# A change to a kernel

A Trainium2 kernel in Tile. Each change is traced through the code before it is run; then its result is given, and at the end why.

## The inputs

From the reference program:

~~~python
D_MODEL = 1024
BATCH = 1
SEQ = 1024
DEPTH = 2
N_MIXERS = 4
GROUP_WIDTH = D_MODEL // N_MIXERS
HEAD_DIM = 64
N_GROUP_HEADS = GROUP_WIDTH // HEAD_DIM
D_FF = 4 * D_MODEL
N_MOD = 6
RMS_EPS = 1e-6
NEG_INF = -1e30
ROPE_THETA = 500000.0
ROPE_DIM = HEAD_DIM // 4
CONV_WIDTH = 3
CMP_BLOCK = 32
CMP_STRIDE = 16
CMP_HIDDEN = 2 * HEAD_DIM
SLC_BLOCK = 64
N_SLC = 16
N_INIT_BLOCKS = 1
N_LOCAL_BLOCKS = 2
FORCE_BONUS = 1e4
WINDOW = 512
Q_BLOCK = 128
N_BRANCH = 3
GLA_DK = HEAD_DIM // 2
GLA_DV = HEAD_DIM
GLA_RANK = 16
GLA_TAU = 16.0
GLA_CHUNK = 64
GMLP_CHUNK = 128
GMLP_DIM = GROUP_WIDTH // N_GROUP_HEADS
SPLIT_SIZES = (
    GROUP_WIDTH, GROUP_WIDTH, GROUP_WIDTH,
    GROUP_WIDTH, 2 * N_BRANCH * HEAD_DIM, N_BRANCH * N_GROUP_HEADS,
    N_GROUP_HEADS * GLA_DK, N_GROUP_HEADS * GLA_DK,
    N_GROUP_HEADS * GLA_DV, N_GROUP_HEADS * GLA_DV, GLA_RANK,
    GROUP_WIDTH, GROUP_WIDTH,
)
D_IN_PROJ = sum(SPLIT_SIZES)
kernel_name = 'hybrid_parallel_group_block'
def setup_inputs(seed: int = 0) -> dict:
    key = jax.random.key(seed)
    ks = jax.random.split(key, 20)
    nrm = lambda k, shape, s: jax.random.normal(k, shape, jnp.float32) * s
    positions = (jax.random.randint(ks[2], (BATCH, 1), 0, SEQ, dtype=jnp.int32)
                 + jnp.arange(SEQ, dtype=jnp.int32)[None, :])
    return {
        'x': nrm(ks[0], (BATCH, SEQ, D_MODEL), 1.0),
        'c': nrm(ks[1], (BATCH, D_MODEL), 1.0),
        'positions': positions,
        'w_in': nrm(ks[3], (DEPTH, D_MODEL, D_IN_PROJ), D_MODEL ** -0.5),
        'conv_w': nrm(ks[4], (DEPTH, CONV_WIDTH, GROUP_WIDTH), CONV_WIDTH ** -0.5),
        'cmp_pos': nrm(ks[5], (DEPTH, 2, CMP_BLOCK, HEAD_DIM), 0.1),
        'cmp_w1': nrm(ks[6], (DEPTH, 2, CMP_BLOCK * HEAD_DIM, CMP_HIDDEN), (CMP_BLOCK * HEAD_DIM) ** -0.5),
        'cmp_w2': nrm(ks[7], (DEPTH, 2, CMP_HIDDEN, HEAD_DIM), CMP_HIDDEN ** -0.5),
        'gla_gate_w2': nrm(ks[8], (DEPTH, GLA_RANK, N_GROUP_HEADS * GLA_DK), GLA_RANK ** -0.5),
        'gla_gate_b': nrm(ks[9], (DEPTH, N_GROUP_HEADS * GLA_DK), 0.1),
        'gmlp_ws': nrm(ks[10], (DEPTH, N_GROUP_HEADS, GMLP_CHUNK, GMLP_CHUNK), 0.5 * GMLP_CHUNK ** -0.5),
        'gmlp_b': 1.0 + nrm(ks[11], (DEPTH, N_GROUP_HEADS, GMLP_CHUNK), 0.1),
        'grp_gain': 1.0 + nrm(ks[12], (DEPTH, D_MODEL), 0.1),
        'w_o': nrm(ks[13], (DEPTH, D_MODEL, D_MODEL), D_MODEL ** -0.5),
        'norm_g': 1.0 + nrm(ks[14], (DEPTH, 4, D_MODEL), 0.1),
        'w_mod': nrm(ks[15], (DEPTH, D_MODEL, N_MOD * D_MODEL), D_MODEL ** -0.5),
        'b_mod': nrm(ks[16], (DEPTH, N_MOD * D_MODEL), 0.02),
        'w_up': nrm(ks[17], (DEPTH, D_MODEL, D_FF), D_MODEL ** -0.5),
        'w_down': nrm(ks[18], (DEPTH, D_FF, D_MODEL), D_FF ** -0.5),
    }
def setup_inputs(seed=0):
    import zlib
    import numpy as np
    out = dict(_drawn_inputs(seed))
    spreads = {}
    factors = {'cmp_pos': 3.356}
    for name, (base, spread) in spreads.items():
        noise = np.random.default_rng([zlib.crc32(name.encode()), seed]).standard_normal(out[name].shape)
        drawn = base * np.exp(spread * noise) if base else spread * noise
        out[name] = __import__('jax').numpy.asarray(drawn.astype(out[name].dtype))
    for name, factor in factors.items():
        out[name] = (out[name] * factor).astype(out[name].dtype)
    return out
~~~

## The kernel

This version passes the check below. Parts that the changes do not touch are left out, as marked.

~~~python
from contextlib import ExitStack
import concourse.bass as bass
import concourse.tile as tile
from concourse import mybir
from concourse._compat import with_exitstack
F32 = mybir.dt.float32
F32R = mybir.dt.float32r
I32 = mybir.dt.int32
AF = mybir.ActivationFunctionType
ALU = mybir.AluOpType
AX = mybir.AxisListType.X
PSUM = bass.MemoryType.PSUM
DRAM = bass.MemoryType.DRAM
DEPTH = 2
T = 512
LATER11 = 6000
LATER = {(0, 0): 0, (0, 1): 800, (1, 0): 800, (1, 1): LATER11}
TT = ("mm", "mm", "t")
NEG = -1e30
EPS = 1e-6
G = 4
NGRP = 32 // G
SHUF = list(range(8, 16)) + list(range(8)) + list(range(16, 32))
TWO_PI = 6.283185307179586
MAGIC = 12582912.0
SIN_C = [1.0 / 6227020800, -1.0 / 39916800, 1.0 / 362880, -1.0 / 5040, 1.0 / 120, -1.0 / 6]
COS_C = [1.0 / 479001600, -1.0 / 3628800, 1.0 / 40320, -1.0 / 720, 1.0 / 24, -1.0 / 2]
# ... lines 28 to 31 left out
def trunk_kernel(ctx, tc, xT, c, pos, freq, sel, w_in, conv_w, cmp_pos, cmp_w1, cmp_w2,
                 gla_w2, gla_b, gmlp_ws, gmlp_b, gains, w_o, norm_g, w_mod, b_mod,
                 w_up, w_down, out):
    nc = tc.nc
    ctx.enter_context(tc.block(schedule_with_timeline_sim=True))
    V, A, P, PE = nc.vector, nc.scalar, nc.gpsimd, nc.tensor
    dma = nc.sync.dma_start
    def pool(name, bufs=1, **k):
        return ctx.enter_context(tc.tile_pool(name=name, bufs=bufs, **k))
    def region(name, side="left"):
        return tc.tile_pool(name=name, bufs=1, reuse_waits="tile", side=side)
# ... lines 43 to 47 left out
    def ps(tag, shape=(128, 512)):
        return psum.tile(list(shape), F32, name="ps_" + tag, tag=tag,
                         bufs={"mm": 2, "ff": 2, "s": 2, "t": 1, "pv": 1}[tag])
    def nt():
        return work.tile([128, T], F32, name="nt", tag="nt", bufs=3)
    def otile():
        return work.tile([128, T], F32, name="of", tag="of", bufs=6)
    def htile():
        return hp.tile([128, T], F32R, name="h", tag="h", bufs=32)
    A.preload_act_table_set("natural_log_exp_and_others")
    ident = const.tile([128, 128], F32, name="ident")
    ones = const.tile([128, 128], F32, name="ones")
    bones = const.tile([128, 128], F32, name="bones")
    tri = const.tile([128, 128], F32, name="tri")
    cm = const.tile([128, 512], F32, name="cm")
    fm = const.tile([128, 128], F32, name="fm")
    cmpm = const.tile([128, 88], F32, name="cmpm")
    eps = const.tile([128, 1], F32, name="eps")
    V.memset(eps, EPS)
    V.memset(ones, 1.0)
    P.affine_select(out=ident, in_=ones, pattern=[[1, 128]], compare_op=ALU.is_equal,
                    fill=0.0, base=0, channel_multiplier=-1)
# ... lines 70 to 72 left out
    P.affine_select(out=tri, in_=bones, pattern=[[1, 128]], compare_op=ALU.is_ge,
                    fill=0.0, base=0, channel_multiplier=-1)
    V.memset(cm, 0.0)
    P.affine_select(out=fm, in_=cm[:, 0:128], pattern=[[1, 128]], compare_op=ALU.is_gt,
                    fill=NEG, base=0, channel_multiplier=-1)
    P.affine_select(out=cmpm, in_=cm[:, 0:88], pattern=[[-16, 88]], compare_op=ALU.is_ge,
                    fill=NEG, base=881, channel_multiplier=1)
    P.affine_select(out=cm[:, 384:512], in_=cm[:, 384:512], pattern=[[-1, 128]],
                    compare_op=ALU.is_ge, fill=NEG, base=0, channel_multiplier=1)
    par = []
    for l in range(DEPTH):
        d = {}
        for name, shape in (("ng", [128, 4, 8]), ("bmod", [128, 48]), ("conv", [128, 3, 2]),
                            ("gain", [128, 8]), ("mod", [128, 6, 8]),
                            ("A1", [128, 8]), ("G1", [128, 8]), ("A2", [128, 8]), ("G2", [128, 8])):
            d[name] = const.tile(shape, F32, name=f"{name}{l}")
        par.append(d)
    def load_params(l, names, load=dma):
        src = {"ng": norm_g, "bmod": b_mod, "conv": conv_w, "gain": gains}
        for n in names:
            load(out=par[l][n], in_=src[n][l])
    KS = const.tile([128, 1024], F32R, name="KS")
    KW = const.tile([128, 1024], F32R, name="KW")
    VS = const.tile([128, 8, 128], F32R, name="VS")
    VW = const.tile([128, 8, 128], F32R, name="VW")
    KC = const.tile([128, 2, 64], F32, name="KC")
    VC = const.tile([64, 128], F32R, name="VC")
    conv_halo = const.tile([128, 2, 2], F32, name="conv_halo")
    cmp_halo = const.tile([128, 2, 16], F32, name="cmp_halo")
    posb = [const.tile([128, 2, 1], F32, name=f"posb{l}") for l in range(DEPTH)]
    sel4 = const.tile([128, 32], F32, name="sel4")
    V.tensor_tensor(out=sel4, in0=ident[:, 0:32], in1=ident[:, 32:64], op=ALU.add)
    for q in (2, 3):
        V.tensor_tensor(out=sel4, in0=sel4, in1=ident[:, 32 * q:32 * q + 32], op=ALU.add)
    st_carry = const.tile([128, 64], F32, name="st_carry")
    V.memset(KC, 0.0)
    def sub(out, a, b):
        V.tensor_tensor(out=out, in0=a, in1=b, op=ALU.subtract)
    def mul(out, a, b, eng=V):
        eng.tensor_tensor(out=out, in0=a, in1=b, op=ALU.mult)
    def add(out, a, b, eng=V):
        eng.tensor_tensor(out=out, in0=a, in1=b, op=ALU.add)
    def stt(out, a, s, b, op0, op1):
        V.scalar_tensor_tensor(out=out, in0=a, scalar=s, in1=b, op0=op0, op1=op1)
    def load(tile, src):
        dma(out=tile, in_=src)
        return tile
    def logsig(out, x, tmp):
        A.activation(tmp, x, AF.Abs)
        A.activation(tmp, tmp, AF.Exp, scale=-1.0)
        A.activation(tmp, tmp, AF.Ln, bias=1.0)
        stt(out, x, 0.0, tmp, ALU.min, ALU.subtract)
    RAWB = {"a": 3, "f": 5, "b": 3}
    HLB = {"a": 4, "f": 6, "b": 4}
    lane_pool = {"a": work}
    def wraw(lane, src, shape):
        raw = lane_pool[lane].tile(shape, F32, name="raw_" + lane, tag="raw_" + lane, bufs=RAWB[lane])
        dma(out=raw, in_=src)
        return raw
    def wtile(lane, shape):
        return lane_pool[lane].tile(shape, F32R, name="w_" + lane, tag="w_" + lane, bufs=HLB[lane])
    def wunit(lane, src, shape):
        raw = wraw(lane, src, shape)
        hi = wtile(lane, shape)
        A.copy(hi, raw)
        lo = wtile(lane, shape)
        sub(lo, raw, hi.bitcast(F32))
        return hi, lo
    beside = {}
    def mm3(ps_ap, wh, wl, xh, xl, start, stop):
        PE.matmul(ps_ap, wh, xh, start=start, stop=False)
        PE.matmul(ps_ap, wh, xl, start=False, stop=False)
        PE.matmul(ps_ap, wl, xh, start=False, stop=stop)
    def gemm(ps_ap, lane, src, h, order=(0, 1, 2, 3, 4, 5, 6, 7)):
        for kh in (order[0] // 4, order[4] // 4):
            hi, lo = wunit(lane, src[:, 4 * kh:4 * kh + 4, :], [128, 4, 128])
            if lane in beside:
                next(beside[lane], None)
            for kk in order:
                if kk // 4 == kh:
                    k = kk % 4
                    mm3(ps_ap, hi[:, k, :], lo[:, k, :], h[kk][0], h[kk][1],
                        kk == order[0], kk == order[7])
    def rms_R(tiles, inv_n, pt="t", cs=slice(0, T), mk=nt):
        acc = mk()[:, cs]
        A.activation(acc, tiles[0][:, cs], AF.Square)
        for t in tiles[1:]:
            sq = mk()[:, cs]
            A.activation(sq, t[:, cs], AF.Square)
            add(acc, acc, sq)
        p = ps(pt)[:, cs]
        with tc.high_priority(offset=400):
            PE.matmul(p, ones, acc, start=True, stop=True)
            return rstd(p, inv_n, mk()[:, cs])
    def rstd(p, inv_n, R):
        A.activation(R, p, AF.Ln, bias=eps, scale=inv_n)
        A.activation(R, R, AF.Exp, scale=-0.5)
        return R
    def make_h(xt, R, Ac, shc):
        h = []
        for k in range(8):
            t = nt()
            stt(t, xt[k], Ac[:, k:k + 1], R, ALU.mult, ALU.mult)
            hi, lo = htile(), htile()
            A.activation(hi, t, AF.Identity, bias=shc[:, k:k + 1])
            stt(lo, t, shc[:, k:k + 1], hi.bitcast(F32), ALU.add, ALU.subtract)
            h.append((hi, lo))
        return h
    def group_out(y, pt, gain):
        R = rms_R(y, 1.0 / 256, pt)
        for k in range(2):
            stt(y[k], y[k], gain[:, k:k + 1], R, ALU.mult, ALU.mult)
        return y
    def split(t):
        hi, lo = htile(), htile()
        A.copy(hi, t)
        sub(lo, t, hi.bitcast(F32))
        return hi, lo
    def residual(y, Gc, R, xo, xnew, cs=slice(0, T)):
        for k in range(8):
            yk = y[k][:, cs]
            stt(yk, yk, Gc[:, k:k + 1], R, ALU.mult, ALU.mult)
            add(yk, yk, xo(k)[:, cs])
            dma(out=xnew[:, k, cs], in_=yk)
    cond = const.tile([128, 1024], F32, name="cond")
    def mod_dot(l, j, k, mk, acc):
        raw = mk(w_mod[l, 8 * j + k], [128, 1024])
        V.tensor_tensor_reduce(out=raw, in0=raw, in1=cond, scale=1.0, scalar=0.0,
                               op0=ALU.mult, op1=ALU.add, accum_out=acc)
    def mod_half(l, j, k, mk):
        mp = work.tile([128, 2], F32, name="mp", tag="mp", bufs=4)
        for kh in range(2):
            raw = mk(w_mod[l, 8 * j + k, :, kh * T:kh * T + T], [128, T])
            V.tensor_tensor_reduce(out=raw, in0=raw, in1=cond[:, kh * T:kh * T + T], scale=1.0, scalar=0.0,
                                   op0=ALU.mult, op1=ALU.add, accum_out=mp[:, kh:kh + 1])
        stt(par[l]["mod"][:, j, k:k + 1], mp[:, 0:1], mp[:, 1:2], par[l]["bmod"][:, 8 * j + k:8 * j + k + 1],
            ALU.add, ALU.add)
    def mod_scale(l, j, ks):
        d = par[l]
        m = d["mod"][:, j, ks]
        if j in (1, 4):
            stt(d["A1" if j == 1 else "A2"][:, ks], m, 1.0, d["ng"][:, 0 if j == 1 else 2, ks],
                ALU.add, ALU.mult)
        if j in (2, 5):
            mul(d["G1" if j == 2 else "G2"][:, ks], m, d["ng"][:, 1 if j == 2 else 3, ks])
    EARLY = (10, 17, 18, 19, 20, 21)
    def start():
        d = par[0]
        early = {}
        with region("kw", "right") as kw, region("rp") as rp, region("su") as su:
            def mk(src, shape):
                t = su.tile(shape, F32, name="mw", tag="mw", bufs=6)
                dma(out=t, in_=src)
                return t
            def wload(n):
                raw = kw.tile([128, 4, 128], F32, name="raw_k", tag="raw_k", bufs=6)
                dma(out=raw, in_=w_in[0, n, :, 0:4, :])
                return raw
            def wlate(n):
                raw = hp.tile([128, 4, 128], F32, name="w_r", tag="h", bufs=32)
                dma(out=raw, in_=w_in[0, n, :, 4:8, :])
                return raw
            def wsplit(raw):
                hi, lo = (hp.tile([128, 4, 128], F32R, name="w_k", tag="h", bufs=32) for _ in range(2))
                A.copy(hi, raw)
                sub(lo, raw, hi.bitcast(F32))
                return hi, lo
            def mload(k):
                return [mk(w_mod[0, 8 * j + k], [128, 1024]) for j in (0, 1)]
            halves = [slice(hf * T, hf * T + T) for hf in range(2)]
            for c_ in halves:
                dma(out=cond[:, c_], in_=c[:, c_].to_broadcast([128, T]))
# ... lines 245 to 252 left out
            for c_ in halves:
                t1, t2 = (su.tile([128, T], F32, name="ct", tag="ct", bufs=4) for _ in range(2))
# ... lines 255 to 262 left out
            R = rstd(p, 1.0 / 1024, su.tile([128, T], F32, name="R0"))
            bm = d["bmod"].rearrange("p (j k) -> p j k", k=8)
            hs = []
            for k in range(8):
                ma = work.tile([128, 2, 1], F32, name="ma", tag="ma", bufs=4)
# ... lines 268 to 270 left out
                add(d["mod"][:, 0:2, k:k + 1], ma, bm[:, 0:2, k:k + 1])
                mod_scale(0, 1, slice(k, k + 1))
                if k + 3 < 8:
                    mws[k + 3] = mload(k + 3)
                mul(xt[k], xt[k], R)
                t = su.tile([128, T], F32, name="ct", tag="ct", bufs=4)
                A.activation(t, xt[k], AF.Identity, scale=d["A1"][:, k:k + 1], bias=d["mod"][:, 0, k:k + 1])
                hs.append(split(t))
                for i, n in enumerate(EARLY):
                    if k == 0:
                        early[n] = ps(("mm", "mm", "ff", "ff", "s", "s")[i])
                    if k < 4:
                        PE.matmul(early[n], raws[i][:, k, :], t, start=k == 0, stop=False)
                    else:
                        hi, lo = late[i]
                        mm3(early[n], hi[:, k - 4, :], lo[:, k - 4, :], hs[k][0], hs[k][1], False, k == 7)
                if k == 1:
                    late = [wsplit(r) for r in late]
            rope_tables(rp, *small)
        load_params(0, ("conv", "gain"), P.dma_start)
        load_params(1, ("ng", "bmod", "conv", "gain"), P.dma_start)
        return hs, early
    def mods_now(l, js, lane):
        for j in js:
            for k in range(8):
                mod_half(l, j, k, lambda src, shape: wraw(lane, src, shape))
                if k == 7:
                    mod_scale(l, j, slice(0, 8))
                yield
    def mods_steps(todo, skip):
        for _ in range(skip):
            yield
        for l, j in todo:
            for k in range(8):
                mod_half(l, j, k, lambda src, shape: wraw("f", src, shape))
                if k == 7:
                    mod_scale(l, j, slice(0, 8))
                yield
    cosd = dram.tile([2, 128, T], F32, name="cosd")
    sind = dram.tile([2, 128, T], F32, name="sind")
    def rope_loads(rp):
        fr = rp.tile([128, 1, 8], F32, name="fr")
        P.dma_start(out=fr, in_=freq.unsqueeze(0).to_broadcast([128, 1, 8]))
        sl = rp.tile([17, 256], F32, name="sl")
        P.dma_start(out=sl, in_=sel)
        pi = rp.tile([128, 8, 1], I32, name="pi")
        P.dma_start(out=pi, in_=pos.unsqueeze(2))
        return fr, sl, pi
    def rope_tables(rp, fr, sl, pi):
        if True:
            def tk(n):
                return rp.tile([128, 8, 8], F32, name=n)
            pf = rp.tile([128, 8, 1], F32, name="pf")
# ... lines 324 to 339 left out
            sc = rp.tile([128, 8, 17], F32, name="sc")
# ... lines 341 to 357 left out
    def conv_part(l, hf, h, rg, lane, st_):
        d = par[l]
        y = []
        for k in range(2):
            p = ps("mm")
            gemm(p, lane, w_in[l, CONV0 + 3 * k], h)
            ah = rg.tile([128, T], F32, name="ah", tag="ah", bufs=2)
            A.copy(ah, p)
            p = ps("mm")
            gemm(p, lane, w_in[l, CONV0 + 3 * k + 1], h)
            z = rg.tile([128, T + 2], F32, name="z", tag="z", bufs=2)
# ... lines 369 to 380 left out
            p = ps("mm")
# ... lines 382 to 385 left out
    def gmlp_part(l, hf, h, rg, lane, st_):
        d = par[l]
        wsT = rg.tile([128, 4, 128], F32, name="wsT")
        dma(out=wsT, in_=gmlp_ws[l])
        P.affine_select(out=wsT, in_=wsT, pattern=[[0, 4], [1, 128]], compare_op=ALU.is_ge,
                        fill=0.0, base=0, channel_multiplier=-1)
        bg = rg.tile([128, 2, 128], F32, name="bg")
        for g in range(4):
            r0 = 64 * (g % 2)
            dma(out=bg[r0:r0 + 64, g // 2, :], in_=gmlp_b[l, g:g + 1].to_broadcast([64, 128]))
        us = []
        xms = []
        for k in range(2):
            p = ps("mm")
            gemm(p, lane, w_in[l, GMLP0 + k], h)
            vf = rg.tile([128, T], F32, name="vf", tag="gv", bufs=3)
            A.copy(vf, p)
            vt = ps(st_[1], (128, 8, 64))
            for j in range(4):
                PE.transpose(vt[:, 2 * j:2 * j + 2, :], vf[:, 128 * j:128 * j + 128], ident)
            mean = rg.tile([128, 8, 1], F32, name="mean", bufs=2)
            V.reduce_sum(out=mean, in_=vt, axis=AX)
            V.tensor_scalar(out=mean, in0=mean, scalar1=1.0 / 64, scalar2=None, op0=ALU.mult)
            xm = rg.tile([128, 8, 64], F32, name="xm", tag="gx", bufs=2)
            sub(xm, vt, mean.to_broadcast([128, 8, 64]))
            sq = rg.tile([128, 8, 64], F32, name="sq", tag="gv", bufs=3)
            A.activation(sq, xm, AF.Square)
            var = rg.tile([128, 8, 1], F32, name="var", bufs=2)
# ... lines 414 to 419 left out
        for k in range(2):
            mx = ps(st_[0], (128, 4, 128))
            for j in range(4):
                for g in range(2):
                    PE.matmul(mx[64 * g:64 * g + 64, j, :], xms[k][:, 2 * j + g, :],
                              wsT[:, 2 * k + g, :], start=True, stop=True)
            t2 = otile()
            add(t2.rearrange("p (j t) -> p j t", j=4), mx, bg[:, k:k + 1, :].to_broadcast([128, 4, 128]))
            p = ps("mm")
            gemm(p, lane, w_in[l, GMLP0 + 2 + k], h)
            mul(t2, t2, p)
            y.append(t2)
        return group_out(y, st_[1], d["gain"][:, 6:8])
    def gate_part(l, hf, h, gr, rg, lane, early={}):
        p = early.get(GLA0)
        if p is None:
            p = ps("mm")
            gemm(p, lane, w_in[l, GLA0], h)
        lrT = rg.tile([32, T], F32, name="lrT")
        V.memset(lrT, 1.0)
        A.copy(lrT[0:16], p[0:16])
        gates = gr.tile([128, 4, 12], F32, name="gates")
        gtmp = gr.tile([128, 4, 12], F32, name="gtmp")
        gs = nt()
        A.copy(gs[0:64], p[0:64])
        gp = ps("t", (128, 4, 64))
        for j in range(4):
            PE.transpose(gp[:, j, :], gs[0:64, 128 * j:128 * j + 128], ident[0:64, 0:64])
        logsig(gates, gp[:, :, 32:44], gtmp)
        A.activation(gates, gates, AF.Exp)
        return gates, lrT
    def gla_part(l, hf, h, rg, lane, st_, lrT):
        d = par[l]
        def gt(shape=(128, T)):
            return rg.tile(list(shape), F32, name="g", tag="g", bufs=10)
        def inproj(k):
            p = ps("mm")
            gemm(p, lane, w_in[l, GLA0 + k], h)
            return p
        w2g = rg.tile([17, 128], F32, name="w2g")
        dma(out=w2g[0:16], in_=gla_w2[l])
        dma(out=w2g[16:17], in_=gla_b[l:l + 1])
        z = ps(st_[0], (128, 4, 128))
        for j in range(4):
            PE.matmul(z[:, j, :], lrT[0:17, 128 * j:128 * j + 128], w2g, start=True, stop=True)
        la, tmp = gt((128, 4, 128)), gt((128, 4, 128))
        logsig(la, z, tmp)
        bp = ps(st_[0], (128, 4, 128))
        for j in range(4):
            PE.matmul(bp[:, j, :], la[:, j, :], tri, start=True, stop=True)
        b = gt((128, 8, 64))
        A.copy(b, bp.rearrange("p j t -> p (j t)").rearrange("p (n t) -> p n t", n=8))
        dec = rg.tile([128, 8, 1], F32, name="dec")
        A.activation(dec, b[:, :, 63:64], AF.Exp, scale=1.0 / 16)
        d1 = gt((128, 8, 64))
        sub(d1, b, b[:, :, 32:33].to_broadcast([128, 8, 64]))
        p = inproj(1)
        lq = gt()
        A.activation(lq, p, AF.Copy, scale=32.0 ** -0.5)
        p = inproj(2)
        lk = gt()
        A.copy(lk, p)
        q1 = gt()
        A.activation(q1, d1.rearrange("p n t -> p (n t)"), AF.Exp, scale=1.0 / 16)
        k1 = gt()
        A.activation(k1, d1.rearrange("p n t -> p (n t)"), AF.Exp, scale=-1.0 / 16)
        mul(k1, k1, lk)
        sub(d1, b[:, :, 63:64].to_broadcast([128, 8, 64]), b)
        k3 = d1.rearrange("p n t -> p (n t)")
        A.activation(k3, k3, AF.Exp, scale=1.0 / 16)
        mul(k3, k3, lk)
        mul(q1, q1, lq)
        q2 = b.rearrange("p n t -> p (n t)")
        A.activation(q2, q2, AF.Exp, scale=1.0 / 16)
        mul(q2, q2, lq)
        kt = ps(st_[1], (128, 4, 128))
        for j in range(4):
            PE.transpose(kt[:, j, :], k3[:, 128 * j:128 * j + 128], ident)
        k3t = gt((128, 4, 128))
        A.copy(k3t, kt)
        vtm = [gt((128, 4, 128)) for _ in range(2)]
        for k in range(2):
            p = inproj(3 + k)
            vf = otile()
            A.copy(vf, p)
            vt = ps(st_[1], (128, 4, 128))
            for j in range(4):
                PE.transpose(vt[:, j, :], vf[:, 128 * j:128 * j + 128], ident)
            A.copy(vtm[k], vt)
        kv = gt((128, 8, 64))
        for r in range(2):
            kp = ps(st_[1], (128, 4, 64))
            for j in range(4):
                for hh in range(4):
                    PE.matmul(kp[32 * hh:32 * hh + 32, j, :],
                              k3t[64 * r:64 * r + 64, j, 32 * hh:32 * hh + 32],
                              vtm[hh // 2][64 * r:64 * r + 64, j, 64 * (hh % 2):64 * (hh % 2) + 64],
                              start=True, stop=True, tile_position=(64 * r, 32 * hh))
            A.copy(kv.rearrange("p (j r) t -> p j r t", r=2)[:, :, r, :], kp)
        st = rg.tile([128, 9, 64], F32, name="st")
        if hf == 0:
            V.memset(st[:, 0, :], 0.0)
        else:
            V.tensor_copy(st[:, 0, :], st_carry)
        for n in range(8):
            stt(st[:, n + 1, :], st[:, n, :], dec[:, n, :], kv[:, n, :], ALU.mult, ALU.add)
        if hf == 0:
            V.tensor_copy(st_carry, st[:, 8, :])
        sgs = []
        for k in range(2):
            p = inproj(5 + k)
            gk, tmp2 = gt(), gt()
            logsig(gk, p, tmp2)
            A.activation(gk, gk, AF.Exp)
            mul(gk, gk, p)
            sgs.append(gk)
        osb = [q1, k1]
        qx = gt((128, 4, 128))
        sb = gt((128, 2, 2, 128))
        am = gt((128, 4, 128))
        for buf in (qx, sb, am):
            P.memset(buf, 0.0)
        for j in range(4):
            for hh in range(4):
                r0 = 32 * hh
                V.tensor_copy(qx[r0:r0 + 32, hh, :], q1[r0:r0 + 32, 128 * j:128 * j + 128])
                V.tensor_copy(sb[r0:r0 + 32, :, hh // 2, 64 * (hh % 2):64 * (hh % 2) + 64],
                              st[r0:r0 + 32, 2 * j:2 * j + 2, :])
            att = ps(st_[0], (128, 4, 128))
            PE.matmul(att, k1[:, 128 * j:128 * j + 128], qx, start=True, stop=True)
            for r in range(2):
                rs = slice(64 * r, 64 * r + 64)
                A.copy(am[rs, :, rs], att[rs, :, rs])
            P.affine_select(out=am, in_=am, pattern=[[0, 4], [1, 128]], compare_op=ALU.is_ge,
                            fill=0.0, base=0, channel_multiplier=-1)
            o = ps(st_[2], (128, 2, 128))
            for k in range(2):
                for hh in (2 * k, 2 * k + 1):
                    r0 = 64 * (hh % 2)
                    PE.matmul(o[r0:r0 + 64, k, :], vtm[k][:, j, r0:r0 + 64], am[:, hh, :],
                              start=True, stop=False)
                for r in range(2):
                    PE.matmul(o[:, k, 64 * r:64 * r + 64], sb[:, r, k, :],
                              q2[:, 128 * j + 64 * r:128 * j + 64 * r + 64],
                              start=False, stop=(r == 1))
            for k in range(2):
                A.copy(osb[k][:, 128 * j:128 * j + 128], o[:, k, :])
        y = []
        for k in range(2):
            sq = otile()
            A.activation(sq, osb[k], AF.Square)
            p = ps(st_[1])
            PE.matmul(p, bones, sq, start=True, stop=True)
            A.activation(sq, p, AF.Ln, bias=eps, scale=1.0 / 64)
            A.activation(sq, sq, AF.Exp, scale=-0.5)
            mul(sq, sq, osb[k])
            mul(sq, sq, sgs[k])
            y.append(sq)
        return group_out(y, st_[1], d["gain"][:, 4:6])
    def nsa_part(l, hf, h, rg, gates, early={}):
        d = par[l]
        ns = 32 * (hf + 1)
        def pt(shape=(128, T)):
            return rg.tile(list(shape), F32, name="p", tag="P", bufs=3)
        def bt(shape=(128, T)):
            return hp.tile(list(shape), F32, name="bp", tag="h", bufs=32)
        def small(shape=(128, 4, 2)):
            return rg.tile(list(shape), F32, name="sm", tag="sm", bufs=16)
        def inproj(k):
            p = early.get(NSA0 + k)
            if p is None:
                p = ps("mm")
                gemm(p, "a", w_in[l, NSA0 + k], h)
            return p
        w2c = wraw("a", cmp_w2[l], [128, 2, 64])
        p = inproj(0)
        kvt = rg.tile([128, 2, 528], F32, name="kvt")
# ... lines 597 to 606 left out
        cos, sin = (rg.tile([128, T], F32, name="cs", tag="q", bufs=4) for _ in range(2))
        dma(out=cos, in_=cosd[hf])
        dma(out=sin, in_=sind[hf])
        def rope(dst, src):
            sw, u = pt(), pt()
            V.stream_shuffle(out=sw, in_=src, mask=SHUF)
            mul(sw, sw, sin, eng=P)
            mul(u, src, cos, eng=P)
            add(dst, sw, u)
        p = inproj(1)
        ks = pt()
        A.copy(ks, p)
        rope(ks, ks)
        tk = slice(hf * T, hf * T + T)
        V.tensor_copy(KS[0:64, tk], ks[0:64])
        sub(KS[64:128, tk], ks[0:64], KS[0:64, tk].bitcast(F32))
# ... lines 623 to 628 left out
        for j in range(4):
            PE.transpose(vt[:, j, :], vf[:, 128 * j:128 * j + 128], ident)
        js = slice(4 * hf, 4 * hf + 4)
        for dst, c0 in ((VS, 0), (VW, 64)):
            A.copy(dst[:, js, 0:64], vt[:, :, c0:c0 + 64])
            sub(dst[:, js, 64:128], vt[:, :, c0:c0 + 64], dst[:, js, 0:64].bitcast(F32))
        qs = rg.tile([128, 2, T], F32, name="qs")
        qr = rg.tile([128, 2, T], F32, name="qr")
# ... lines 637 to 640 left out
        CT = "pv" if (l, hf) == (0, 0) else "mm"
        def compress():
# ... lines 643 to 649 left out
            def partial(col):
                hid = ps(CT, (128, 2, 128))
                for jj in range(2):
                    for i in range(16):
                        c = i % 4
                        PE.matmul(hid[32 * c:32 * c + 32, jj, :], col(jj, i), ws[4 * jj + i // 4][:, i % 4, :],
                                  start=i < 4, stop=i >= 12, tile_position=(0, 32 * c))
                hs = pt((128, 2, 128))
                A.copy(hs, hid)
                return hs
            if hf == 0:
                pos2 = pt((128, 2, 64))
                V.memset(pos2, 0.0)
                for jj in range(2):
                    rows = slice(64 * jj, 64 * jj + 64)
                    dma(out=pos2[0:64, jj, 0:32], in_=cmp_pos[l, rows, :])
                    dma(out=pos2[64:128, jj, 0:31], in_=cmp_pos[l, rows, 1:32])
                hb = partial(lambda jj, i: pos2[:, jj, 2 * i:2 * i + 32])
                pb = ps(CT, (128, 2, 2))
                for jj in range(2):
                    PE.matmul(pb[:, jj, :], hb[:, jj, :], sel4[:, 0:2], start=True, stop=True)
                A.copy(posb[l], pb[:, :, 0:1])
            hx = partial(lambda jj, i: k5[:, jj, i // 8:i // 8 + 32, 2 * (i % 8)])
            hp_ = ps(CT, (128, 2, 32))
            for jj in range(2):
                PE.matmul(hp_[:, jj, :], hx[:, jj, :], sel4, start=True, stop=True)
            hs = pt((128, 2, 32))
            add(hs, hp_, posb[l].to_broadcast([128, 2, 32]))
            act = pt((128, 2, 32))
            logsig(act, hs, pt((128, 2, 32)))
            A.activation(act, act, AF.Exp)
            mul(hs, hs, act)
            kc = ps(CT, (128, 2, 64))
            for r in range(2):
                PE.matmul(kc[64 * r:64 * r + 64, 0, 0:32], w2c[:, 0, :], hs[:, 0, :],
                          start=True, stop=True)
            for r in range(2):
                rs = slice(64 * r, 64 * r + 64)
                A.copy(KC[rs, r, 32 * hf:32 * hf + 32], kc[rs, 0, 0:32])
            vc = ps(CT, (128, 64))
            hr = slice(32 * hf, 32 * hf + 32)
            PE.matmul(vc[hr, :], hs[:, 1, :], w2c[:, 1, :], start=True, stop=True,
                      tile_position=(0, 32 * hf))
            A.copy(VC[hr, 0:64], vc[hr, :])
            sub(VC[hr, 64:128], vc[hr, :], VC[hr, 0:64].bitcast(F32))
        compress()
        yN = qs
        for j in range(4):
            i = 4 * hf + j
            tj = slice(128 * j, 128 * j + 128)
            qh = rg.tile([128, 4, 128], F32R, name="qh", tag="q", bufs=4)
            ql = rg.tile([128, 4, 128], F32R, name="ql", tag="q", bufs=4)
            for r in range(2):
                rs = slice(64 * r, 64 * r + 64)
                hv = qh.rearrange("p (k r) t -> p k r t", r=2)[:, :, r, :]
                lv = ql.rearrange("p (k r) t -> p k r t", r=2)[:, :, r, :]
                ro = slice(64 - 64 * r, 128 - 64 * r)
                V.tensor_copy(hv[rs], qr[rs, :, tj])
                sub(lv[rs], qr[rs, :, tj], hv[rs].bitcast(F32))
                for v in (hv, lv):
                    dma(out=v[ro].bitcast(F32), in_=v[rs].bitcast(F32))
            pv = ps("pv", (128, 4, 128))
            first = [True]
            tt = [0]
            TG = ("t",) if (l, hf) == (0, 0) else TT
            def attend(cols, kn, vst, last, h0=0, nh=4):
                tt[0] += 1
                tp = ps(TG[tt[0] % len(TG)], (128, nh, 128))
                for hh in range(nh):
                    PE.transpose(tp[0:kn, hh, :], cols(h0 + hh), ident)
                th = wtile("a", [128, nh, 128])
                A.copy(th[0:kn], tp[0:kn])
                tl = wtile("a", [128, nh, 128])
                sub(tl[0:kn], tp[0:kn], th[0:kn].bitcast(F32))
                PE.matmul(pv[:, h0:h0 + nh, :], vst, th[0:kn], start=first[0], stop=False)
                PE.matmul(pv[:, h0:h0 + nh, :], vst, tl[0:kn], start=False, stop=last)
                first[0] = False
            def weights(L, gate, nm=None):
                nh = L.shape[1]
# ... lines 729 to 748 left out
            def gate(bi):
                return gates[:, j, :].rearrange("p (h b) -> p h b", b=3)[:, :, bi:bi + 1]
            def branch(bi, KX, VX, pieces, far, h0, nh, last):
                two = far or len(pieces) == 2
                NM, L = small((128, nh, 2)), small((128, nh, 2))
                tiles = {}
                for pi, (k0, kn) in enumerate(pieces):
                    w = 128 * kn
                    diag = k0 + kn == i + 1
                    for hh in range(nh):
                        sp = ps("s")
                        PE.matmul(sp[:, 0:w], qh[:, h0 + hh, :], KX[:, 128 * k0:128 * k0 + w],
                                  start=True, stop=False)
                        PE.matmul(sp[:, 0:w], ql[:, h0 + hh, :], KX[:, 128 * k0:128 * k0 + w],
                                  start=False, stop=True)
                        pp = bt()
                        nmh = NM[:, hh, pi:pi + 1]
# ... lines 766 to 771 left out
                        else:
                            V.reduce_max(out=nmh, in_=sp[:, 0:w], axis=AX, negate=True)
                            A.activation(pp[:, 0:w], sp[:, 0:w], AF.Exp, bias=nmh,
                                         accum_out=L[:, hh, pi:pi + 1])
                        tiles[pi, hh] = pp
                if far:
                    sp = ps("s", (128, nh, 128))
                    kx = KX[:, 128 * (i - 4):128 * (i - 3)]
                    for hh in range(nh):
                        PE.matmul(sp[:, hh, :], qh[:, h0 + hh, :], kx, start=True, stop=False)
                        PE.matmul(sp[:, hh, :], ql[:, h0 + hh, :], kx, start=False, stop=True)
                    pf = bt((128, nh, 128))
                    add(pf, sp, fm.unsqueeze(1).to_broadcast([128, nh, 128]))
                    V.reduce_max(out=NM[:, :, 1:2], in_=pf, axis=AX, negate=True)
                    for hh in range(nh):
                        A.activation(pf[:, hh, :], pf[:, hh, :], AF.Exp, bias=NM[:, hh, 1:2],
# ... lines 788 to 796 left out
                if far:
                    mul(pf, pf, s[:, :, 1:2].to_broadcast([128, nh, 128]))
                    attend(lambda hh: pf[:, hh - h0, :], 128, VX[:, i - 4, :], False, h0, nh)
                for pi, (k0, kn) in enumerate(pieces):
                    for kk in range(kn):
                        attend(lambda hh: tiles[pi, hh - h0][:, 128 * kk:128 * kk + 128], 128,
                               VX[:, k0 + kk, :], last and k0 + kk == i, h0, nh)
            if i < 4:
                branch(1, KS, VS, [(0, i + 1)], False, 0, 4, False)
            else:
                branch(1, KS, VS, [(0, 4), (4, i - 3)], False, 0, 4, False)
            branch(2, KW, VW, [(max(0, i - 3), min(i + 1, 4))], i >= 4, 0, 4, False)
            sp = ps("s", (128, 4, 64))
            for k in range(2):
                PE.matmul(sp[:, 2 * k:2 * k + 2, 0:ns], qs[:, k, tj], KC[:, :, 0:ns],
                          start=True, stop=True)
            pc = pt((128, 4, 64))
            add(pc[:, :, 0:ns], sp[:, :, 0:ns], cmpm[:, 56 - 8 * i:56 - 8 * i + ns].unsqueeze(1).to_broadcast([128, 4, ns]))
            V.memset(pc[:, :, 0:1], NEG)
            nm = small((128, 4, 1))
            V.reduce_max(out=nm, in_=pc[:, :, 0:ns], axis=AX, negate=True)
            V.tensor_scalar(out=nm, in0=nm, scalar1=-0.1 * NEG, scalar2=None, op0=ALU.min)
            L = small()
            for hh in range(4):
                A.activation(pc[:, hh, 0:ns], pc[:, hh, 0:ns], AF.Exp, bias=nm[:, hh, :],
                             accum_out=L[:, hh, 0:1])
            V.tensor_scalar(out=L[:, :, 0:1], in0=L[:, :, 0:1], scalar1=1e-30, scalar2=None, op0=ALU.max)
            s = weights(L, gate(0))
            mul(pc[:, :, 0:ns], pc[:, :, 0:ns], s[:, :, 0:1].to_broadcast([128, 4, ns]))
            attend(lambda hh: pc[:, hh, 0:ns], ns, VC[0:ns, :], True)
            for r in range(2):
                yr = yN[64 * r:64 * r + 64, :, tj]
                pr = pv.rearrange("p (k r) t -> p k r t", r=2)[:, :, r, :]
                A.copy(yr, pr[0:64])
                add(yr, pr[64:128], yr)
        return [yN[:, 0, :], yN[:, 1, :]]
    xa = [dram.tile([2, 128, 8, T], F32, name=f"xa{l}") for l in range(DEPTH)]
    xb = dram.tile([2, 128, 8, T], F32, name="xb")
    h2 = {}
    def ytile():
        return work.tile([128, T], F32, name="y", tag="y", bufs=8)
    def norm(l, hf, xt):
        d = par[l]
        R = rms_R(xt, 1.0 / 1024)
        return make_h(xt, R, d["A1"], d["mod"][:, 0, :])
    def mix(l, hf, h, between=None, early={}):
        d = par[l]
        gain = d["gain"]
        with ExitStack() as es:
            gr = es.enter_context(region("gates"))
            if l == 0 and hf == 0:
                sx = ("ff", "ff", "ff")
                with wbs:
                    beside["b"] = mods_now(0, (2, 4, 3), "b")
                    with region("gl", "right") as rg:
                        gates, lrT = gate_part(l, hf, h, gr, rg, "a", early)
                        yn = nsa_part(l, hf, h, es.enter_context(region("ns")), gates, early)
                        ol = gla_part(l, hf, h, rg, "b", sx, lrT)
                    with region("cv", "right") as rg, region("gm", "right") as rg2:
                        og = gmlp_part(l, hf, h, rg2, "b", sx)
                        oc = conv_part(l, hf, h, rg, "b", sx)
                    for _ in beside.pop("b"):
                        pass
            else:
                sx = ("s", "t", "pv")
                with region("cv") as rg, region("gm") as rg2:
                    oc = conv_part(l, hf, h, rg, "a", sx)
                    og = gmlp_part(l, hf, h, rg2, "a", sx)
                with region("gl") as rg:
                    gates, lrT = gate_part(l, hf, h, gr, rg, "a")
                    ol = gla_part(l, hf, h, rg, "a", sx, lrT)
                yn = nsa_part(l, hf, h, es.enter_context(region("ns")), gates)
            on = group_out(yn, "t", gain[:, 2:4])
            outs = [split(t) for t in oc + og + ol + on]
        res = None
        opening = (l, hf) == (0, 0)
        with region("wo", "right" if opening else "left") as rg:
            y = []
            for o in range(8):
                p = ps("mm")
                gemm(p, "a", w_o[l, o], outs, (6, 7, 4, 5, 2, 3, 0, 1) if opening else range(8))
                yo = rg.tile([128, T], F32, name="yo", tag="yo", bufs=8)
                A.copy(yo, p)
                y.append(yo)
            if between is not None:
                res = between()
            with tc.high_priority(offset=-LATER[l, hf]):
                R = rms_R(y, 1.0 / 1024)
                residual(y, d["G1"], R,
                         lambda k: load(rg.tile([128, T], F32, name="xo", tag="xo", bufs=8 if opening else 4),
                                        (xT[hf] if l == 0 else xb[hf])[:, k, :]), xa[l][hf])
                R = rms_R(y, 1.0 / 1024)
                h2[hf] = make_h(y, R, d["A2"], d["mod"][:, 3, :])
        if opening:
            lane_pool["f"] = pool("ff", side="right")
        return res
    def ff(l, hf, todo=()):
        if not todo:
            return ff_body(l, hf, None)
        steps = mods_steps(todo, 5 if hf == 0 else 20)
        y = ff_body(l, hf, lambda: next(steps, None))
        assert next(steps, 0) == 0
        return y
    def ff_body(l, hf, step):
        d = par[l]
        h = h2[hf]
        y = [None] * 8
        hid = {}
        ffp = lane_pool["f"]
        def up(n):
            p = ps("ff")
            gemm(p, "f", w_up[l, n], h)
            r = ffp.tile([128, T], F32, name="r", tag="r", bufs=1)
            A.activation(r, p, AF.Relu)
            A.activation(r, r, AF.Square)
            hi = ffp.tile([128, T], F32R, name="hid", tag="hid", bufs=8)
            A.copy(hi, r)
            lo = ffp.tile([128, T], F32R, name="hid", tag="hid", bufs=8)
            sub(lo, r, hi.bitcast(F32))
            hid[n] = (hi, lo)
            if step:
                step()
        def wlast(n):
            raw = wraw("f", w_down[l, NGRP - 1, n], [128, G, 128])
            hi, lo = (hp.tile([128, G, 128], F32R, name="wl", tag="h", bufs=32) for _ in range(2))
            A.copy(hi, raw)
            sub(lo, raw, hi.bitcast(F32))
            return hi, lo
        def down(g, cs=slice(0, T), ws=None, yo=None):
            for n in range(8):
                hi, lo = ws[n] if ws else wunit("f", w_down[l, g, n], [128, G, 128])
                p = ps("ff")[:, cs]
                for k in range(G):
                    xh, xl = hid[G * g + k]
                    mm3(p, hi[:, k, :], lo[:, k, :], xh[:, cs], xl[:, cs], k == 0, k == G - 1)
                if g == 0:
                    y[n] = ytile()
                    A.copy(y[n], p)
                else:
                    yn = yo() if yo else y[n]
                    add(yn[:, cs], y[n][:, cs], p)
                    y[n] = yn
                if step and n % 2:
                    step()
        last = (l, hf) == (DEPTH - 1, 1)
        parts = [slice(0, T // 2), slice(T // 2, T)] if last else [slice(0, T)]
        def spare():
            return hp.tile([128, T], F32, name="sp", tag="h", bufs=32)
        xo = [load(spare(), xa[l][hf][:, k, :]) for k in range(8)] if last else None
        def finish(cs, R, xo, o):
            residual(y, d["G2"], R, xo, o, cs)
        for n in range(G):
            up(n)
# ... lines 950 to 956 left out
        if last:
            for cs in parts:
                down(NGRP - 1, cs, ws)
            Rs = [rms_R(y, 1.0 / 1024, cs=cs, mk=spare) for cs in parts]
            for cs, R in zip(parts, Rs):
                finish(cs, R, lambda k: xo[k], out[hf])
            return None
        with region("fin") as rg:
            down(NGRP - 1, yo=None if l else lambda: rg.tile([128, T], F32, name="yf", tag="yf", bufs=8))
            R = rms_R(y, 1.0 / 1024)
            finish(slice(0, T), R,
                   lambda k: load(rg.tile([128, T], F32, name="xo", tag="xo", bufs=4) if l == 0 else spare(),
# ... lines 969 to 971 left out
    def load_x(hf):
        xt = []
        for k in range(8):
            t = ytile()
            dma(out=t, in_=xT[hf, :, k, :])
            xt.append(t)
        return xt
    wbs = ExitStack()
    lane_pool["b"] = wbs.enter_context(region("wb", "right"))
    h, early = start()
    xt = load_x(1)
    h = mix(0, 0, h, lambda: norm(0, 1, xt), early)
    mix(0, 1, h)
    h = ff(0, 0, ((0, 5), (1, 1), (1, 0), (1, 2), (1, 4), (1, 3)))
    mix(1, 0, h)
    h = ff(0, 1, ((1, 5),))
    mix(1, 1, h)
    ff(1, 0)
    ff(1, 1)
def _columns():
    o = dict(a_h=0, a_b=256, a_c=512, q=768, k_cmp=1024, v_cmp=1088, k_slc=1152, v_slc=1216,
# ... lines 993 to 1014 left out
def _lay(inputs):
    import numpy as np
    g = {k: np.asarray(v) for k, v in inputs.items()}
    D = DEPTH
# ... lines 1019 to 1051 left out
def kernel(**inputs):
# ... lines 1053 to 1059 left out
    for name, a in _lay(inputs).items():
        a = _np.ascontiguousarray(a)
        arrays[f"in_{name}_dram"] = a
        args.append(nc.dram_tensor(f"in_{name}_dram", a.shape, _mybir.dt.from_np(a.dtype), kind="ExternalInput").ap())
    args.append(nc.dram_tensor("out_0_dram", (2, 128, 8, 512), F32, kind="ExternalOutput").ap())
# ... lines 1065 to 1070 left out
~~~

## The check

Each version is built for the chip and then run in the instruction-level simulator with its race detector on. The run must end, and the outputs must be finite and agree with the reference within bounds. A version can fail by a data race, a semaphore race, a deadlock, NaN or inf, wrong values, a read of memory that it has not written, or a refusal by the build. The simulator fills memory that was never written with NaN and refuses most reads of bytes that still belong to an earlier tile. Tile gives a tile its slot at its first write; tiles of one tag take their slots in the order in which the code first writes them, while other ready work may be reordered; a deadlock over slots is found when the kernel is built.

## Change 1, to the kernel above

~~~diff
--- before.py
+++ after.py
@@ -533,20 +533,16 @@
             A.activation(gk, gk, AF.Exp)
             mul(gk, gk, p)
             sgs.append(gk)
-        osb = [q1, k1]
-        qx = gt((128, 4, 128))
-        sb = gt((128, 2, 2, 128))
+        osb = [lq, lk]
         am = gt((128, 4, 128))
-        for buf in (qx, sb, am):
-            P.memset(buf, 0.0)
+        P.memset(am, 0.0)
         for j in range(4):
+            cs = slice(128 * j, 128 * j + 128)
+            att = ps(st_[0], (128, 4, 128))
             for hh in range(4):
-                r0 = 32 * hh
-                V.tensor_copy(qx[r0:r0 + 32, hh, :], q1[r0:r0 + 32, 128 * j:128 * j + 128])
-                V.tensor_copy(sb[r0:r0 + 32, :, hh // 2, 64 * (hh % 2):64 * (hh % 2) + 64],
-                              st[r0:r0 + 32, 2 * j:2 * j + 2, :])
-            att = ps(st_[0], (128, 4, 128))
-            PE.matmul(att, k1[:, 128 * j:128 * j + 128], qx, start=True, stop=True)
+                hs = slice(32 * hh, 32 * hh + 32)
+                PE.matmul(att[:, hh, :], k1[hs, cs], q1[hs, cs], start=True, stop=True,
+                          tile_position=(32 * hh, 0))
             for r in range(2):
                 rs = slice(64 * r, 64 * r + 64)
                 A.copy(am[rs, :, rs], att[rs, :, rs])
@@ -559,11 +555,14 @@
                     PE.matmul(o[r0:r0 + 64, k, :], vtm[k][:, j, r0:r0 + 64], am[:, hh, :],
                               start=True, stop=False)
                 for r in range(2):
-                    PE.matmul(o[:, k, 64 * r:64 * r + 64], sb[:, r, k, :],
-                              q2[:, 128 * j + 64 * r:128 * j + 64 * r + 64],
-                              start=False, stop=(r == 1))
+                    for hh in (2 * k, 2 * k + 1):
+                        r0 = 64 * (hh % 2)
+                        hs = slice(32 * hh, 32 * hh + 32)
+                        PE.matmul(o[r0:r0 + 64, k, 64 * r:64 * r + 64], st[hs, 2 * j + r, :],
+                                  q2[hs, 128 * j + 64 * r:128 * j + 64 * r + 64],
+                                  start=False, stop=(r == 1), tile_position=(32 * hh, r0))
             for k in range(2):
-                A.copy(osb[k][:, 128 * j:128 * j + 128], o[:, k, :])
+                A.copy(osb[k][:, cs], o[:, k, :])
         y = []
         for k in range(2):
             sq = otile()
~~~

### Trace

1. The diff, hunk by hunk.
 - `osb = [lq, lk]` replaces `[q1, k1]`. `qx` and `sb` go, so tag `g` (10 slots) has two fewer tiles, and `P.memset` now covers only `am`.
 - The `V.tensor_copy` calls into `qx` and `sb` are removed. `att` (PSUM tag `st_[0]`) becomes four matmuls with K=32 at `tile_position=(32 * hh, 0)`, each into `att[:, hh, :]`.
 - The state matmuls into `o` (tag `st_[2]`) become eight per j, with K=32 and 64 output partitions, at `(32 * hh, r0)`. They read `st` directly.
 - The evacuation writes `osb[k][:, cs]`.

2. Slots of tag `g`. Does holding `lq` and `lk` to the end exhaust the 10 slots?
 - The first writes in order are la, tmp, b, d1, lq, lk, q1, k1, k3t, vtm0, vtm1, kv, gk0, tmp2, gk1, tmp2, am.
 - At kv the live tiles are b, lq, lk, q1, k1, k3t, vtm0, vtm1 and kv, which is 9; la, tmp and d1 have had their last reads.
 - gk0 takes d1's place, since k3 was last read by the `kt` transposes. The first tmp2 takes k3t's place after the kp matmuls.
 - gk1 takes the first tmp2's place. The second tmp2 takes kv's place after the eight `stt` calls that build `st`.
 - am takes the second tmp2's place. The live set is then b, lq, lk, q1, k1, vtm0, vtm1, gk0, gk1 and am: exactly 10. Every release comes from earlier code that does not wait on the new tile, so no cycle forms.

3. `osb` contents. Does writing `lq` and `lk` destroy a later read?
 - `lq` is last read by `mul(q1, q1, lq)` and `mul(q2, q2, lq)`. `lk` is last read by `mul(k1, k1, lk)` and `mul(k3, k3, lk)`. All four precede the loop, and Tile tracks the write after read.
 - j=0 writes columns 0:128, j=1 writes 128:256 and j=3 writes 384:512, so all 512 columns are written before `A.activation(sq, osb[k], AF.Square)`. Meanwhile `q1` and `k1` stay intact for later j. This closes.

4. Arithmetic of `att`.
 - The old product had `qx[r0:r0+32, hh, :]` nonzero only on head hh's rows, with zeros elsewhere from the memset. Column block hh was therefore the sum over rows 32hh to 32hh+31 of k1 times q1.
 - The new matmul contracts exactly those rows: lhsT `k1[hs, cs]` is [32,128], rhs `q1[hs, cs]` is [32,128], and the output is [128,128]. The values are equal.
 - Row start 0/32/64/96 matches the operand's start partition, and output partition 0 matches column 0. The Trainium skill's tensor engine page gives (32i, 0) as a legal position for K=32.

5. Arithmetic of `o`.
 - The old `sb[r0:r0+32, r, hh // 2, 64 * (hh % 2):...]` held head hh's state in output rows 64(hh%2) to +64. The new call reads `st[hs, 2 * j + r, :]` straight into `o[r0:r0+64, k, ...]`, which is the same head and the same rows.
 - j=0 uses state slices 0 and 1; j=3 uses 6 and 7, within the nine. All were written by the initial copy or memset and by the `stt` loop.
 - For hh=3 the position is (96, 64), the output starts at partition 64, and the operands start at partition 96. The operands agree with the position.

6. Accumulation bits in `o`. Can one start erase another group?
 - For k=0 the starts go to partitions 0:64 and 64:128, which are different quadrants. The four accumulating matmuls follow.
 - Only after that does k=1 issue its starts, which clear the bank's bits. The k=0 sums are complete by then, and k=1 writes columns 128:256. No partial sum is lost. In `att` each start is a complete sum on its own columns, so clearing bits there costs nothing.

7. Removed waits. Dropping `qx` and `sb` removes the Vector-to-PE dependencies for the copies. The new matmuls read `q1` and `st`, whose Vector writes Tile still orders ahead of PE. No reader loses its producer.

8. PSUM placement of the four `att` writes. Are they ordered with one another?
 - `att` is [128, 4, 128] in fp32: 4 × 128 × 4 = 2048 bytes per partition, exactly one bank.
 - hh=0 writes bytes 0:512 from row tile 0. hh=1 writes 512:1024 from row tile 32, hh=2 writes 1024:1536 from row tile 64, and hh=3 writes 1536:2048 from row tile 96. Each covers all 128 partitions, so all four quadrants.
 - The matmuls are consecutive on PE with no semaphore between them, and they occupy disjoint row groups. The Trainium skill's tensor engine page says such row tiles run concurrently, starting about 4 ns apart; with 128 columns each, their write streams overlap.
 - The Trainium skill's PSUM page states that different row tiles cannot access the same bank at the same time, that software must synchronise them, and that two such writes into one bank × quadrant raise a collision.
 - Disjoint columns do not help, since each bank in a partition is one memory. In-order completion does not help either: it orders the ends, not the cycles of writing.

9. Does Tile add the missing order? Within one tile it serialises accesses to a bank by two different engines, but gives two TensorE instructions queue order only, and that is insufficient across row tiles of one tiling mode. Nothing in the hunk separates them, since `att` is one tile for all four heads. The printed `kp` code gives each row half its own `ps(st_[1], ...)` tile, evacuated before the next where the tag has one slot, so within one tile the row position is constant. The `partial` matmuls stay on row 0. The new `att` has neither property, so the suspicion stands.

10. The `o` matmuls.
 - For k=0, row tile 0 writes partitions 0:64 and row tile 32 writes partitions 64:128 of the same bank. Their quadrants differ, so the measured bank × quadrant case does not strictly apply, though the vendor's wording is per bank.
 - For k=1 the row tiles are 64 and 96, again on separate quadrants. This is a weaker instance than `att`.

11. Weighing. Values, slots, shapes, bits and initialisation all close. The unordered writes of four row tiles into one bank are met at j=0 of the first `gla_part`, on any schedule, since the four matmuls have no wait between them. The forecast is a PSUM bank conflict reported as a data race. The remaining doubt is whether the detector models row-tile concurrency for these fp32 matmuls.

Verdict before the run: it fails with a data race (chance of passing: 14 in 100).

### Result

The version failed with a data race.

~~~text
PsumBankConflict: PSUM bank conflict (core 0): PE WRITE(ps_ff_1912) and the earlier PE WRITE(ps_ff_1912) both use PSUM bank 4, partitions 0-31, and nothing orders them: the earlier instruction is PE instruction #488 and engine PE is only synchronized with PE instructions through #478. PSUM collision: two Tensor Engine matmuls from different row tiles (stationary operands at SBUF partitions 0 and 32, tiling mode 32x128) write the same PSUM bank quadrant (partitions 0-127 and 0-127) without ordering. The PE array runs different row tiles of one tiling mode concurrently; on trn2 this is NRT error 1004 (PSUM_COLLISION) at 4 or more fp32 columns per matmul and silently wrong sums at 1-2 columns.
Prior Instruction I-1913 :  PE Matmult out=[dt.float32@ps_ff_1912_set:[[512, 128], [1, 128]]] in=[dt.float32@g_1597_set:[[512, 32], [1, 128]], dt.float32@g_1599_set:[[512, 32], [1, 128]]] start_tensor_calc=True stop_tensor_calc=True tile_size=(32, 128) tile_position=(0, 0) 
Current Instruction I-1914 :  PE Matmult out=[dt.float32@ps_ff_1912_set+128:[[512, 128], [1, 128]]] in=[dt.float32@g_1597_set+16384:[[512, 32], [1, 128]], dt.float32@g_1599_set+16384:[[512, 32], [1, 128]]] start_tensor_calc=True stop_tensor_calc=True tile_size=(32, 128) tile_position=(32, 0) 
~~~

## Trying a fix

Step 8 found it: the message's I-1913 and I-1914 are heads 0 and 1 of the new `att` matmuls, at positions (0, 0) and (32, 0), both writing `ps_ff_1912` in bank 4. Step 10's `o` tiles mix row tiles too, so both need one PSUM tile per head.

~~~diff
--- before.py
+++ after.py
@@ -539,29 +539,25 @@
         for j in range(4):
             cs = slice(128 * j, 128 * j + 128)
-            att = ps(st_[0], (128, 4, 128))
             for hh in range(4):
                 hs = slice(32 * hh, 32 * hh + 32)
-                PE.matmul(att[:, hh, :], k1[hs, cs], q1[hs, cs], start=True, stop=True,
+                att = ps(st_[0], (128, 128))
+                PE.matmul(att, k1[hs, cs], q1[hs, cs], start=True, stop=True,
                           tile_position=(32 * hh, 0))
-            for r in range(2):
-                rs = slice(64 * r, 64 * r + 64)
-                A.copy(am[rs, :, rs], att[rs, :, rs])
+                for r in range(2):
+                    rs = slice(64 * r, 64 * r + 64)
+                    A.copy(am[rs, hh, rs], att[rs, rs])
             P.affine_select(out=am, in_=am, pattern=[[0, 4], [1, 128]], compare_op=ALU.is_ge,
                             fill=0.0, base=0, channel_multiplier=-1)
-            o = ps(st_[2], (128, 2, 128))
-            for k in range(2):
-                for hh in (2 * k, 2 * k + 1):
-                    r0 = 64 * (hh % 2)
-                    PE.matmul(o[r0:r0 + 64, k, :], vtm[k][:, j, r0:r0 + 64], am[:, hh, :],
-                              start=True, stop=False)
+            for hh in range(4):
+                k, r0 = hh // 2, 64 * (hh % 2)
+                hs = slice(32 * hh, 32 * hh + 32)
+                o = ps(st_[2], (128, 128))
+                PE.matmul(o[r0:r0 + 64, :], vtm[k][:, j, r0:r0 + 64], am[:, hh, :],
+                          start=True, stop=False)
                 for r in range(2):
-                    for hh in (2 * k, 2 * k + 1):
-                        r0 = 64 * (hh % 2)
-                        hs = slice(32 * hh, 32 * hh + 32)
-                        PE.matmul(o[r0:r0 + 64, k, 64 * r:64 * r + 64], st[hs, 2 * j + r, :],
-                                  q2[hs, 128 * j + 64 * r:128 * j + 64 * r + 64],
-                                  start=False, stop=(r == 1), tile_position=(32 * hh, r0))
-            for k in range(2):
-                A.copy(osb[k][:, cs], o[:, k, :])
+                    PE.matmul(o[r0:r0 + 64, 64 * r:64 * r + 64], st[hs, 2 * j + r, :],
+                              q2[hs, 128 * j + 64 * r:128 * j + 64 * r + 64],
+                              start=False, stop=(r == 1), tile_position=(32 * hh, r0))
+                A.copy(osb[k][r0:r0 + 64, cs], o[r0:r0 + 64, :])
         y = []
         for k in range(2):
~~~

Live tiles sit in different banks, and a reused slot makes PE wait for the scalar copies that followed the previous head's matmuls, so no two 32-row tiles meet unordered in a bank. Tags `ff` and `s` keep two slots, `t` and `pv` one; each tile is drained before the next needs it, so no deadlock is expected. The remaining doubt is the detector's view of a 128-row start followed by a 32-row accumulation in `o`, a mode change that the first error hid. Chance of passing: 86 in 100.

The patched version passed the check.

The pass confirms that one tile per head cures the `att` conflict in the simulator; the patched version was not run on a chip. It does not bear out "both need one PSUM tile per head" for `o`, whose hunk no run tested alone. Direct reads of `q1` and `st` stay; given up are overlap between heads that share a slot, the wide evacuations and, under the one-slot tag `pv`, all overlap between the heads' `o` tiles.

## Why change 1 failed

The deciding rule stands in the Trainium skill's PSUM page and in the message: different row tiles of one tiling mode may not write one bank × quadrant at the same time, and queue order on PE does not separate them. Before the change, the K=128 matmul with the zero-padded `qx` wrote the whole of `att` in one instruction from one row tile.

The fault is not only the simulator's: the PSUM page gives error 1004 for such writes as measured on trn2.

The trace in hindsight. Steps 8 and 9 decided it, with the right cause.

Step 2 is false in its order. It says "la, tmp" and "gk0 takes d1's place", but `logsig` writes its third argument first (`A.activation(tmp, x, AF.Abs)`), so tmp precedes la and each tmp2 precedes its gk. The first tmp2 thus comes before gk0, and the second before gk1. The final live count of 10 still holds.

The result settles step 11's doubt: the detector does model row-tile concurrency for these fp32 matmuls. Step 10's `o` case is neither confirmed nor refuted: the message names an `att` pair, and the patched version gives each head its own `o` tile. Step 10 compares the two heads of one k and leaves out heads 0 and 2: their row tiles, 0 and 64, both write partitions 0:64 of the one `o` bank, with the K=128 start matmuls of k=1 between them.

To carry over. When a change issues matmuls of one tiling mode at different row tile positions, as by splitting one K=128 matmul into several K=32 ones, check whether their outputs share a PSUM bank and quadrant with no wait between them; disjoint columns and PE queue order do not separate them.
